# A change to a kernel

A Trainium2 kernel in Tile for eight cores. Each change is traced through the code before it is run; then its result is given, and at the end why.

## The inputs

From the reference program:

~~~python
D_MODEL = 1024
BATCH = 1
SEQ = 512
DEPTH = 2
N_META = 16
CHUNK = 128
EPS = 1e-6
SSD_HEADS = 16
SSD_HEAD_DIM = 64
SSD_INNER = SSD_HEADS * SSD_HEAD_DIM
SSD_GROUPS = 4
SSD_STATE = 128
SSD_CONV = 4
SSD_XBC = SSD_INNER + 2 * SSD_GROUPS * SSD_STATE
RET_HEADS = 4
RET_QK_DIM = 256
RET_V_DIM = 256
RET_QK_WIDTH = RET_HEADS * RET_QK_DIM
RET_WIDTH = RET_HEADS * RET_V_DIM
SB_HEADS = 16
SB_HEAD_DIM = 64
SB_WIDTH = SB_HEADS * SB_HEAD_DIM
LRU_WIDTH = 1024
LRU_BLOCKS = 8
LRU_BLOCK = LRU_WIDTH // LRU_BLOCKS
LRU_CONV = 4
LRU_C = 8.0
FFN_DIM = 2816
FFN_CONV = 3
MIX0_IN = SSD_INNER + SSD_XBC + SSD_HEADS + 2 * RET_QK_WIDTH + 2 * RET_WIDTH
MIX0_OUT = SSD_INNER + RET_WIDTH
MIX1_IN = 3 * SB_WIDTH + 2 * LRU_WIDTH
MIX1_OUT = SB_WIDTH + LRU_WIDTH
kernel_name = 'hybrid_ssd_retention_stickbreak_rglru_block'
~~~

The reference program's inputs, by name, type and shape, before any split over the cores:

~~~text
x: bfloat16 [1, 512, 1024]
meta_tokens: bfloat16 [16, 1024]
l0_mix_norm: bfloat16 [1024]
l0_w_in: bfloat16 [1024, 7184]
l0_ssd_conv_w: bfloat16 [4, 2048]
l0_ssd_conv_b: bfloat16 [2048]
l0_ssd_dt_bias: bfloat16 [16]
l0_ssd_a_log: bfloat16 [16]
l0_ssd_d: bfloat16 [16]
l0_ssd_norm: bfloat16 [1024]
l0_ret_norm: bfloat16 [1024]
l0_w_out: bfloat16 [2048, 1024]
l0_ffn_norm: bfloat16 [1024]
l0_ffn_w_in: bfloat16 [1024, 5632]
l0_ffn_conv_w: bfloat16 [3, 5632]
l0_ffn_conv_b: bfloat16 [5632]
l0_ffn_w_out: bfloat16 [2816, 1024]
l1_mix_norm: bfloat16 [1024]
l1_w_in: bfloat16 [1024, 5120]
l1_lru_conv_w: bfloat16 [4, 1024]
l1_lru_conv_b: bfloat16 [1024]
l1_lru_wa: bfloat16 [8, 128, 128]
l1_lru_ba: bfloat16 [1024]
l1_lru_wx: bfloat16 [8, 128, 128]
l1_lru_bx: bfloat16 [1024]
l1_lru_lambda: bfloat16 [1024]
l1_w_out: bfloat16 [2048, 1024]
l1_ffn_norm: bfloat16 [1024]
l1_ffn_w_in: bfloat16 [1024, 5632]
l1_ffn_conv_w: bfloat16 [3, 5632]
l1_ffn_conv_b: bfloat16 [5632]
l1_ffn_w_out: bfloat16 [2816, 1024]
final_norm: bfloat16 [1024]
~~~

## The kernel

This version passes the check below. Parts that the changes do not touch are left out, as marked.

~~~python
import math
import ml_dtypes
import numpy as np
import concourse.bass as bass
import concourse.tile as tile
from concourse import mybir
CORES = ("core_a", "core_b", "hbm")
F32 = mybir.dt.float32
BF = mybir.dt.bfloat16
HF = mybir.dt.float16
A = mybir.ActivationFunctionType
O = mybir.AluOpType
AX = mybir.AxisListType
T = 528
D = 1024
HALVES = ((0, 272), (272, 256))
CH = ((0, 16), (16, 128), (144, 128), (272, 128), (400, 128))
HCH = ((0, 1, 2), (3, 4))
FT = (128, 128, 96)
EPS = 1e-6
def input_shard_spec():
    return {
# ... lines 23 to 64 left out
class K:
    def __init__(self, tc, ins, outs):
        self.tc, self.nc, self.ins, self.out = tc, tc.nc, ins, outs[0]
        self.nsem = self.npsum = 0
    def bcast(self, dst, src, pattern="R p f -> S p R f", sem=None):
        sem = sem or self.sem()
        inc = self.cc.remote_dma_broadcast_einops(dst[:], src[:], remote_sem=sem, repeat=pattern)
        self.cc.wait_inc(sem, inc, acquire=[dst[:]])
    def sem(self):
        self.nsem += 1
        return self.cc.sems[self.nsem - 1]
    def warm(self, k):
        ps = self.psum("warm")
        for _ in range(k):
            self.nc.tensor.matmul(
                ps[:, :], self.nones[:], self.nones[:].unsqueeze(1).to_broadcast([128, 4, 128]), start=True, stop=True
            )
    def psum_turns(self, first):
        while (self.npsum - first) % 8:
            self.psum("pad")
    def psum(self, name, dt=F32):
        self.npsum += 1
        return self.pp.tile([128, 512 if dt == F32 else 1024], dt, name=name, tag="ps")
# ... lines 88 to 110 left out
    def wt(self, shape, dt, name):
        return self.wp.tile(shape, dt, name=name)
    def exchanged(self):
        wt = self.wt
        per = lambda shape, dt, name: [wt(shape(n, len(HCH[h])), dt, f"{name}{h}") for h, (_, n) in enumerate(HALVES)]
# ... lines 116 to 128 left out
    def load(self):
# ... lines 130 to 145 left out
        self.cf = wt([128, 2, 128], F32, "cf")
        nc.scalar.preload_act_table_set("exp_and_others")
        nc.sync.dma_start(self.xt[:16, 0, :], ins["meta_tokens"][:, :])
        nc.sync.dma_start(self.xt[:, 1, :], ins["x"][0, 0:128, :])
# ... lines 150 to 192 left out
        with tc.If(pid < 4) as arm:
            lo = within(pid)
            cw, cb = ins["l0_ssd_conv_w"], ins["l0_ssd_conv_b"]
            two = lambda a: a.rearrange("k (j c) -> k j c", j=2)[:, :, bass.ds(lo * 128, 128)]
            v2 = lambda r0, r1: V0[r0:r1, 256:512].rearrange("k (j c) -> k j c", j=2)
            dma(V0[0:4, 0:256], cw[:, bass.ds(lo * 256, 256)])
            dma(v2(0, 4), two(cw[:, 1024:2048]))
# ... lines 200 to 213 left out
        VF = self.VF = wt([4, 2, 2, 352], BF, "vfrows")
# ... lines 215 to 218 left out
        V = self.V = wt([11, 128], BF, "vrows")
# ... lines 220 to 244 left out
        for h in (0, 1):
            nc.gpsimd.memset(self.act[(1, 4)[h]][96:128, 0, :], 0.0)
    def wload(self, out, in_, after):
        d = self.nc.sync.dma_start(out, in_)
        if after is not None:
            self.tc.add_manual_dep(
                d.ins, after.ins.name, mybir.DependencyInfo(mybir.DependencyClass.Sync, mybir.DependencyReason.DATA)
            )
    def load_mix(self, l, after=None):
        self.wload(self.Wout[l][:], self.ins[f"l{l}_w_out"].rearrange("(kt p) c -> p kt c", p=128), after)
    def load_fin(self, l, after=None):
        fi = self.ins[f"l{l}_ffn_w_in"].rearrange("(kt p) c -> p kt c", p=128)
        for j in range(2):
            self.wload(
                self.Fin[l][:, :, j * 352 : j * 352 + 352], fi[:, :, bass.ds(self.pid * 352 + j * 2816, 352)], after
            )
    def load_fout(self, l, after=None):
        fo = self.ins[f"l{l}_ffn_w_out"].rearrange("(r f) c -> f r c", f=352)
        for i in range(3):
            self.wload(self.Fout[l][: FT[i], i * 8 : i * 8 + 8, :], fo[i * 128 : i * 128 + FT[i], :, :], after)
    def embed(self):
# ... lines 266 to 269 left out
        def norm(c):
            sz = CH[c][1]
            nc.scalar.activation(self.junk[:sz], self.xt[:sz, c, :], A.Square, accum_out=ss[:sz, c : c + 1])
            nc.vector.tensor_scalar(v[:sz, c : c + 1], ss[:sz, c : c + 1], 1.0 / D, EPS, O.mult, O.add)
            nc.gpsimd.tensor_tensor(rs[:sz, c : c + 1], v[:sz, c : c + 1], self.mhalf[:sz, 0:1], O.pow)
        self.warm(9)
        norm(0)
        norm(1)
        self.scale(0)
        turn = self.turn(0)
        norm(2)
        self.scale(1)
        norm(3)
        self.scale(2)
        norm(4)
        self.warm(3)
        self.evict(0, turn)
    def scale(self, c):
        sz = CH[c][1]
        xn = self.xns[c][:sz]
        self.nc.vector.tensor_scalar(xn, self.xt[:sz, c, :], self.rs0[:sz, c : c + 1], None, O.mult)
        self.nc.vector.tensor_tensor(xn, xn, self.g0[:sz], O.mult)
    def turn(self, c):
        nc = self.nc
        sz = CH[c][1]
        tv = self.psum("tpx", HF)[:, :].rearrange("p (k t) -> p k t", k=8)
        for k in range(8):
            nc.tensor.transpose(tv[:, k, :sz], self.xns[c][:sz, k * 128 : k * 128 + 128], self.identh[:sz, :sz])
        return tv
    def evict(self, c, tps):
        nc = self.nc
        h, lo = self.at(c)
        sz = CH[c][1]
        for g, f in enumerate((nc.scalar.copy, nc.scalar.copy if c < 2 else nc.vector.tensor_copy)):
            f(self.hT[h][:, g * 4 : g * 4 + 4, lo : lo + sz], tps[:, g * 4 : g * 4 + 4, :sz])
    def embed_rest(self, cs):
        for c in cs:
            turn = self.turn(c)
            if c == 2:
                self.scale(3)
            self.evict(c, turn)
            if c < 3:
                self.warm(1)
            if c == 2:
                self.scale(4)
    def at(self, c):
        h = c // 3
        return h, CH[c][0] - HALVES[h][0]
    def vectors0(self):
        nc = self.nc
        pv0 = self.psum("pv0", BF)
        for i in range(4):
            nc.tensor.transpose(pv0[:, i * 8 : i * 8 + 6], self.V0[:, i * 128 : i * 128 + 128], self.ident[:6, :6])
        nc.vector.tensor_copy(self.vec0[:], pv0[:, :32].rearrange("p (i k) -> p i k", i=4)[:, :, :6])
# ... lines 324 to 340 left out
    def vectors_out(self):
        nc = self.nc
        pv, to = self.pvec
        nc.vector.tensor_copy(self.vec[:, :32], pv[:, :32])
        nc.vector.tensor_copy(self.vec[:96, 32:48], pv[:96, 32:48])
        nc.vector.tensor_copy(self.vec[:, 48:59], pv[:, 64:75])
        nc.vector.tensor_copy(self.hres[:], to[:, :T])
    NORMS = ("l0_ffn_norm", "l1_mix_norm", "l1_ffn_norm")
    def scale_res(self, l, h):
        t0, n = HALVES[h]
        s = slice(t0, t0 + n)
        self.nc.vector.tensor_scalar(self.hrg[:, s], self.hres[:, s], self.vcol(self.NORMS[l]), None, O.mult)
    def build_ffn_diag(self, l, i, eng):
        m = FT[i]
        for j in (0, 1):
            for k in range(3):
                eng.tensor_scalar(
                    self.dgf[:m, i % 2 * 6 + j * 3 + k, :m], self.identh[:m, :m], self.ftap(l, j, i, k), None, O.mult
                )
    def agroup(self, h, i):
        return (2 + i, 0) if h else ((1, 0) if i == 2 else (0, i))
    def ftap(self, l, j, i, k):
        x = self.vcol_f[l, j, i] + k
        return self.vec[: FT[i], x : x + 1]
    def vcol(self, name, i=0, p=128):
        j = 48 + self.vr[name] + i
        return self.vec[:p, j : j + 1]
    def fbias(self, l, j, i):
        x = self.vcol_f[l, j, i] + 3
        return self.vec[: FT[i], x : x + 1]
# ... lines 371 to 384 left out
    def mm_in(self, ps, W, c0, m, hT, t0, n):
        for k in range(8):
            i = self.nc.tensor.matmul(ps[:m, :n], W[:, k, c0 : c0 + m], hT[:, k, t0 : t0 + n], start=k == 0, stop=k == 7)
        return i
    def l0_tiles(self, p):
        t = lambda shape, dt, name, **k: p.tile(shape, dt, name=name, **k)
        self.vec0 = self.wt([128, 4, 6], F32, "vec0")
        self.vec = self.wt([128, 48 + 11], F32, "vec")
        u = self.u = dict(
# ... lines 394 to 397 left out
            L=[t([128, 4, sz], HF, f"u_L{c}") for c, (_, sz) in enumerate(CH)],
# ... lines 399 to 410 left out
    def layer0(self):
# ... lines 412 to 430 left out
        self.scale_res(0, 1)
        self.build_ffn_diag(0, 2, nc.vector)
    def y_sq(self, c, eng=None, q=None):
        nc, t = self.nc, self.l0t
        sz = CH[c][1]
        jk = t([128, 256], BF, "yjunk", tag="yjunk", bufs=2)
        if q is None:
            q = t([128, 4], F32, "yq", tag="yq", bufs=4)[:, :]
            self.yr[c] = q
        y = self.yv[c]
        if eng is nc.vector:
            nc.vector.scalar_tensor_tensor(jk[:sz], y, 1.0, y, O.mult, O.mult, accum_out=q[:sz, 0:1])
        else:
            nc.scalar.activation(jk[:sz], y, A.Square, accum_out=q[:sz, 0:1])
    def y_pow(self, c):
        nc, q = self.nc, self.yr[c]
        sz = CH[c][1]
        nc.gpsimd.tensor_scalar(q[:sz, 1:2], q[:sz, 0:1], 1.0 / 256, EPS, O.mult, O.add)
        nc.gpsimd.tensor_tensor(q[:sz, 2:3], q[:sz, 1:2], self.mhalf[:sz, 0:1], O.pow)
        self.yr[c] = q[:sz, 2:3]
    def y_out(self, c, h, yn):
# ... lines 452 to 457 left out
        for j in range(2):
            o, i, g = self.yT[h][:, j, lo : lo + sz], pt[:, j * 128 : j * 128 + sz], self.vec0[:, j, 5:6]
            if c == 4:
                nc.vector.tensor_scalar(o, i, g, None, O.mult)
            else:
                nc.scalar.activation(o, i, A.Copy, scale=g)
    def ssd_a(self):
        tc, nc, hT, W0, u, t = self.tc, self.nc, self.hT, self.W0, self.u, self.l0t
        v0, dgs, cbuf, xbc, zs = self.vec0, u["dgs"], u["b"], u["x"], u["z"]
        S = u["s"]
# ... lines 468 to 474 left out
        def proj(hf, i):
            t0, n = HALVES[hf]
            ps = self.psum("pin")
            self.mm_in(ps, W0[i // 2], i % 2 * 128, 128, hT[hf], 0, n)
            (nc.scalar.copy if hf else nc.vector.tensor_copy)(cbuf[:, i, 3 + t0 : 3 + t0 + n], ps[:, :n])
        def ldec(c):
            t0, sz = CH[c]
# ... lines 482 to 493 left out
            for h in range(4):
                nc.scalar.activation(u["L"][c][:sz, h, :], pv[:sz, h, :sz], A.Exp, bias=ncs[:sz, c * 4 + h : c * 4 + h + 1])
        def conv(hf, i):
            t0, n = HALVES[hf]
            ps = self.psum("pcv")
            for k in range(4):
                nc.tensor.matmul(ps[:, :n], dgs[:, i * 4 + k, :], cbuf[:, i, t0 + k : t0 + k + n], start=k == 0, stop=k == 3)
            nc.scalar.activation(xbc[:, i, t0 : t0 + n], ps[:, :n], A.Silu, bias=v0[:, i, 4:5])
        self.embed_rest((1, 2))
        proj(0, 0)
        self.embed_rest((3, 4))
        nc.scalar.activation(ea[:, 0:4], self.bc4[:, 1, :], A.Exp)
        nc.scalar.preload_act_table(A.Softplus)
        proj(0, 1)
# ... lines 508 to 514 left out
        pdv = c4(pdt[:, :20])
        nc.vector.tensor_tensor(dtr[:16, 0:4], pdt[:16, 0:4], self.bc4[:16, 0, :], O.add)
        nc.vector.tensor_tensor(
            c4(dtr)[:, 1:5, :], pdv[:, 1:5, :], self.bc4[:, 0, :].unsqueeze(1).to_broadcast([128, 4, 4]), O.add
        )
        nc.scalar.activation(dt, dtr, A.Softplus)
        nc.scalar.preload_act_table_set("exp_and_others")
        nc.vector.scalar_tensor_tensor(adt[:16, 0:4], dt[:16, 0:4], -1.0, ea[:16, 0:4], O.mult, O.mult)
        nc.vector.scalar_tensor_tensor(
# ... lines 524 to 531 left out
        nc.vector.tensor_scalar(ncs, pcs[:, 0:20], -1.0, None, O.mult)
        nc.vector.tensor_tensor(dd, pcs[:, 32:52], ncs, O.add)
        nc.scalar.activation(etot, pcs[:, 32:52], A.Exp)
        nc.scalar.activation(ecs, pcs[:, 0:20], A.Exp)
        nc.scalar.activation(dst, dd, A.Exp)
        pd = self.psum("pd")
        for j in range(2):
# ... lines 539 to 545 left out
        self.vectors0()
        for i, eng in ((2, nc.vector), (3, nc.vector), (0, nc.gpsimd), (1, nc.gpsimd)):
            for k in range(4):
                eng.tensor_scalar(dgs[:, i * 4 + k, :], self.identh[:], v0[:, i, k : k + 1], None, O.mult)
        proj(0, 3)
        for c in range(2, 5):
            ldec(c)
        nc.scalar.preload_act_table_set("silu_and_others")
        for i in (2, 3, 0, 1):
            conv(0, i)
        zm, za = self.zproj, self.zgate
        s0m, s0c, s0x, s1m, s1v, s1p, s2v, s2m = self.ssd_steps()
        def s0(c):
            s0m(c)
            s0x(c)
            s0c(c)
# ... lines 562 to 592 left out
        s2v(2)
        conv(1, 2)
        conv(1, 3)
        conv(1, 0)
        s0m(3)
        s0m(4)
        conv(1, 1)
        s0c(3)
        s0c(4)
# ... lines 602 to 618 left out
        for i, e in ((1, nc.vector), (0, nc.scalar)):
            sq(3 + i, e, q[:, i : i + 1])
        nc.vector.tensor_scalar(q[:, 2:4], q[:, 0:2], 1.0 / 256, EPS, O.mult, O.add)
        nc.gpsimd.tensor_tensor(q[:, 4:6], q[:, 2:4], self.mhalf[:, 0:2], O.pow)
        for i in (0, 1):
            self.yr[3 + i] = q[:, 4 + i : 5 + i]
# ... lines 625 to 631 left out
    def zproj(self, c, ks=range(8)):
        nc = self.nc
        zps = self.zps = getattr(self, "zps", {})
        sz = CH[c][1]
        hf, lo = self.at(c)
        ps = zps[c] = zps.get(c) or self.psum("pz")
        for k in ks:
            nc.tensor.matmul(ps[:sz, :256], self.hT[hf][:, k, lo : lo + sz], self.W0[2][:, k, 0:256], start=k == 0, stop=k == 7)
    def zgate(self, c):
        sz = CH[c][1]
        self.nc.scalar.activation(self.u["z"][:sz, c, :], self.zps[c][:sz, :256], A.Silu)
    def ssd_steps(self):
        nc, u, t = self.nc, self.u, self.l0t
        xbc, zs, dgs, state, stb = u["x"], u["z"], u["dgs"], u["st"], u["stb"]
        S = u["s"]
        _, dt, _, _, etot, dst, ecs, _, _ = (S[:, i, :] for i in range(9))
        D_ = self.ssd_d = getattr(self, "ssd_d", {})
        def s0m(c):
            t0, sz = CH[c]
            sc = self.psum("psc")
            nc.tensor.matmul(sc[:sz, :sz], xbc[:, 2, t0 : t0 + sz], xbc[:, 3, t0 : t0 + sz], start=True, stop=True)
            tb = None
            if c < 4:
                tb = self.psum("ptb", HF)
                nc.tensor.transpose(tb[:sz, :128], xbc[:, 2, t0 : t0 + sz], self.identh[:, :])
            D_[c] = sc, tb
        def s0c(c):
            sz = CH[c][1]
            sc, tb = D_[c]
            xd, xw, bt, m = self.sw[c % 3]
            scs = t([128, 128], HF, "scs", tag="scs", bufs=2)
            nc.scalar.copy(scs[:sz, :sz], sc[:sz, :sz])
            if c < 4:
                nc.scalar.copy(bt[:sz], tb[:sz, :128])
            nc.vector.tensor_tensor(
                m[:sz, :, :sz], scs[:sz, :sz].unsqueeze(1).to_broadcast([sz, 4, sz]), u["L"][c][:sz], O.mult
            )
        def s0x(c):
            t0, sz = CH[c]
            tpp = self.psum("ptx", HF)
            for i in (0, 1):
                nc.tensor.transpose(tpp[:sz, i * 128 : i * 128 + 128], xbc[:, i, t0 : t0 + sz], self.identh[:, :])
            xd, xw, bt, m = self.sw[c % 3]
            r3 = lambda a: a[:sz].rearrange("p (h e) -> p h e", h=4)
            b4 = lambda a: a[:sz, c * 4 : c * 4 + 4].unsqueeze(2).to_broadcast([sz, 4, 64])
            nc.vector.tensor_tensor(r3(xd), tpp[:sz, 0:256].rearrange("p (h e) -> p h e", h=4), b4(dt), O.mult)
            if c < 4:
                (nc.gpsimd if c < 3 else nc.vector).tensor_tensor(r3(xw), r3(xd), b4(dst), O.mult)
        def s1m(c):
            t0, sz = CH[c]
# ... lines 682 to 699 left out
        def s1v(c):
# ... lines 701 to 704 left out
            if c < 4:
                pst = D_[c][-2]
                if c == 0:
                    nc.vector.tensor_copy(stb[:], pst[:, :256])
                    nc.vector.tensor_copy(state[:], pst[:, :256])
                else:
                    nc.vector.tensor_tensor(stb[:], state[:], pst[:, :256], O.add)
            y = t([128, 256], F32, "y", tag="y", bufs=3)
            if c == 3:
                yi = t([128, 256], F32, "yi")
                nc.vector.tensor_tensor(r3(y[:]), r3(py[:, 256:512]), b4(ecs), O.mult)
                nc.scalar.copy(yi[:], py[:, 0:256])
                nc.gpsimd.tensor_tensor(y[:], y[:], yi[:], O.add)
                nc.gpsimd.tensor_tensor(y[:], y[:], zs[:, c, :], O.mult)
            elif c:
                nc.vector.tensor_tensor(r3(y[:sz]), r3(py[:sz, 256:512]), b4(ecs[:sz]), O.mult)
                nc.vector.tensor_tensor(y[:sz], y[:sz], py[:sz, 0:256], O.add)
                nc.vector.tensor_tensor(y[:sz], y[:sz], zs[:sz, c, :], O.mult)
            else:
                nc.vector.tensor_tensor(y[:sz], py[:sz, 0:256], zs[:sz, c, :], O.mult)
            if c in (1, 2):
                nc.vector.tensor_tensor(state[:], state[:], pst[:, :256], O.add)
            self.yv[c] = y[:sz]
        def s1p(c):
            e4 = etot[:, c * 4 + 4 : c * 4 + 8].unsqueeze(2).to_broadcast([128, 4, 64])
            st3 = state[:].rearrange("p (h e) -> p h e", h=4)
            nc.gpsimd.tensor_tensor(st3, st3, e4, O.mult)
        def s2v(c):
            sz = CH[c][1]
            yn = D_[c] = t([128, 256], HF, "yn", tag="yn", bufs=2)
            nc.vector.tensor_scalar(yn[:sz], self.yv[c], self.yr[c], None, O.mult)
        def s2m(c):
            self.y_out(c, 0 if c < 3 else 1, D_[c])
        return s0m, s0c, s0x, s1m, s1v, s1p, s2v, s2m
    def ret_a(self):
# ... lines 740 to 742 left out
        def qkproj(hf, i):
            t0, n = HALVES[hf]
            ps = self.psum("pqk")
            self.mm_in(ps, W0[i // 2], i % 2 * 128, 128, hT[hf], 0, n)
            nc.scalar.copy(qk[:, i, t0 : t0 + n], ps[:, :n])
        def rotate(hf, b):
            t0, n = HALVES[hf]
            s = slice(t0, t0 + n)
            x1, x2 = qk[:, b, s], qk[:, b + 1, s]
            a1, a2, a3, a4 = (t([128, 272], F32, f"a{i}", tag=f"ra{i}", bufs=1) for i in range(4))
            nc.vector.tensor_tensor(a1[:, :n], x1, cos[:, s], O.mult)
            nc.vector.tensor_tensor(a2[:, :n], x2, sin[:, s], O.mult)
            nc.vector.tensor_tensor(rt[:, b, s], a1[:, :n], a2[:, :n], O.subtract)
            nc.vector.tensor_tensor(a3[:, :n], x1, sin[:, s], O.mult)
            nc.vector.tensor_tensor(a4[:, :n], x2, cos[:, s], O.mult)
            nc.vector.tensor_tensor(rt[:, b + 1, s], a3[:, :n], a4[:, :n], O.add)
        def vg(c):
            sz = CH[c][1]
            hf, lo = self.at(c)
            ps = self.psum("pvg")
            for k in range(8):
                nc.tensor.matmul(ps[:sz, :512], hT[hf][:, k, lo : lo + sz], W0[2][:, k, :], start=k == 0, stop=k == 7)
            vf = t([128, 256], F32, "vf", tag="vf", bufs=2)
            vm = t([128, 1], F32, "vm", tag="vm", bufs=2)
            nc.scalar.activation(vf[:sz], ps[:sz, :256], A.Copy, accum_out=vm[:sz])
            nc.scalar.activation(gs[:sz, c, :], ps[:sz, 256:512], A.Silu)
            nc.vector.tensor_scalar(vm[:sz], vm[:sz], -1.0 / 256, None, O.mult)
            nc.vector.tensor_scalar(vt[:sz, c, :], vf[:sz], vm[:sz, 0:1], None, O.add)
        self.embed_rest((1, 2))
        for i in range(4):
# ... lines 773 to 775 left out
            if i % 2:
                rotate(0, i - 1)
        nc.scalar.preload_act_table_set("silu_and_others")
        for c in range(3):
            vg(c)
        P = self.ret_scores(0)
# ... lines 782 to 794 left out
    def ret_scores(self, hf):
# ... lines 796 to 799 left out
        P = []
# ... lines 801 to 830 left out
    def ret_fin(self, hf, c):
        sz = CH[c][1]
        yn = self.l0t([128, 256], HF, "yn", tag="yn", bufs=2)
        self.nc.vector.scalar_tensor_tensor(yn[:sz], self.yv[c], self.yr[c], self.u["z"][:sz, c, :], O.mult, O.mult)
        self.y_out(c, hf, yn)
    def ret_b(self):
        for o in self.ret_out(1, self.ret_scores(1)):
            self.ret_fin(1, o)
    def finish_1(self, l, h, ps):
        nc = self.nc
        t0, n = HALVES[h]
        s = slice(t0, t0 + n)
        nc.vector.scalar_tensor_tensor(
            self.hs_[h][:], ps[:, :n], self.vcol(self.NORMS[l]), self.hrg[:, s], O.mult, O.add
        )
        self.bcast(self.hg[h], self.hs_[h])
        nc.vector.tensor_tensor(self.hres[:, s], ps[:, :n], self.hres[:, s], O.add)
        sq = self.tp.tile([128, 272], BF, name="hsq", tag="hsq")
        nc.scalar.activation(sq[:, :n], self.hres[:, s], A.Square, scale=D**-0.5)
        return sq
    def finish_2(self, l, h, sq):
        nc = self.nc
        t0 = HALVES[h][0]
        pss = self.psum("phs")
        for i, c in enumerate(HCH[h]):
            lo = CH[c][0] - t0
            nc.tensor.matmul(pss[:, i : i + 1], sq[:, lo : lo + 128], self.ones[:, :], start=True, stop=True)
        nc.vector.tensor_scalar(self.ss[h][:], pss[:, : len(HCH[h])], EPS / 8, None, O.add)
        self.bcast(self.sg[h], self.ss[h])
        if l < 2:
            self.scale_res(l + 1, h)
    def finish(self, l, mm, mid=None):
        g = mm(0)
        next(g)
        if mid:
            mid()
        q0 = self.finish_1(l, 0, next(g))
        g = mm(1)
        if l == 0:
            self.warm(4)
        next(g)
        self.finish_2(l, 0, q0)
        q1 = self.finish_1(l, 1, next(g))
        self.later = lambda: self.finish_2(l, 1, q1)
    def start_h(self, l, h):
        nc = self.nc
        nch = len(HCH[h])
        s = self.tp.tile([128, 3], F32, name="hsum", tag="hsum")
        r = self.tp.tile([128, 3], F32, name="hr", tag="hr")
        nc.vector.tensor_reduce(s[:, :nch], self.sg[h][:].rearrange("p r c -> p c r"), AX.X, O.add)
        nc.gpsimd.tensor_tensor(r[:, :nch], s[:, :nch], self.mhalf[:, :nch], O.pow)
        return r
    def start_rb(self, h, r):
        nc = self.nc
        n = HALVES[h][1]
        bc = self.rbc(h, r, "h")
        rb = self.tp.tile([128, 272], F32, name="rb", tag="rb")
        nc.scalar.copy(rb[:, :n], bc[:, :n])
        return rb
    def mix_out(self, l):
        nc = self.nc
        def mm(h):
            n = HALVES[h][1]
            ps = self.psum("pmo")
            for i in range(16):
                r, j = i // 2, i % 2
                kt = r * 2 + j if l == 0 else j * 8 + r
                nc.tensor.matmul(ps[:, :n], self.Wout[l][:, kt, :], self.yg[h][:, r, j, :], start=i == 0, stop=i == 15)
                if i == 9:
                    yield
            yield ps
        self.finish(2 * l, mm)
    def ffn(self, l):
        tc, nc = self.tc, self.nc
        dg = self.dgf
        with tc.sbuf_pool(name=f"ffn{l}", bufs=1) as p:
            t = lambda shape, dt, name, **k: p.tile(shape, dt, name=name, **k)
            ub = t([128, 6, 2 + T], HF, f"ub{l}")
            nc.vector.memset(ub[:, :, 0:2], 0.0)
            act, ag = self.act, self.ag
            def gate(h, i, g, u, ubias):
                n, m = HALVES[h][1], FT[i]
                x, y = self.agroup(h, i)
                a = act[x][:, y, :]
                sg = t([128, 272], HF, "sgate", tag="sgate", bufs=2)
                if ubias is None:
                    nc.scalar.activation(sg[:m, :n], g, A.Silu)
                else:
                    nc.scalar.activation(sg[:m, :n], g, A.Silu, bias=self.fbias(l, 0, i))
                def mul():
                    if ubias is None:
                        nc.vector.tensor_tensor(a[:m], u, sg[:m, :n], O.mult)
                    else:
                        nc.vector.scalar_tensor_tensor(a[:m], u, ubias, sg[:m, :n], O.add, O.mult)
                    if (x, y) != (0, 0):
                        self.bcast(ag[x], act[x], pattern="R p j f -> S p R j f")
                return mul
            def conv_pe(h, i):
                t0, n = HALVES[h]
                m = FT[i]
                pc = []
                for j in (0, 1):
                    ps = self.psum("pfc")
                    x = j * 3 + i
                    for k in range(3):
                        nc.tensor.matmul(
                            ps[:m, :n], dg[:m, i % 2 * 6 + j * 3 + k, :m], ub[:m, x, t0 + k : t0 + k + n], start=k == 0, stop=k == 2
                        )
                    pc.append(ps)
                return gate(h, i, pc[0][:m, :n], pc[1][:m, :n], self.fbias(l, 1, i))
            def conv_v(h, i, between):
                t0, n = HALVES[h]
                m = FT[i]
                cv = []
                for j in (0, 1):
                    x = j * 3 + i
                    c = t([128, 272], F32, "fcv", tag="fcv", bufs=4)
                    nc.scalar.activation(
                        c[:m, :n], ub[:m, x, t0 : t0 + n], A.Identity, scale=self.ftap(l, j, i, 0), bias=self.fbias(l, j, i)
                    )
                    cv.append(c[:m, :n])
                between()
                for k in (1, 2):
                    for j in (0, 1):
                        x = j * 3 + i
                        nc.vector.scalar_tensor_tensor(
                            cv[j], ub[:m, x, t0 + k : t0 + k + n], self.ftap(l, j, i, k), cv[j], O.mult, O.add
                        )
                return gate(h, i, cv[0], cv[1], None)
            nc.scalar.preload_act_table_set("silu_and_others")
            pend = None
            mul = lambda: None
            rs = {0: self.start_h(2 * l, 0)}
            if l == 0:
                self.build_ffn_diag(0, 1, nc.gpsimd)
            for h, (t0, n) in enumerate(HALVES):
                rb = None
                for i in range(3):
                    m = FT[i]
                    held = []
                    for j in (0, 1):
                        ps = self.psum("pfi")
                        self.mm_in(ps, self.Fin[l], j * 352 + i * 128, m, self.hg[h], 0, n)
                        held.append((j, ps))
                        if pend and (h, i, j) == (1, 2, 0):
                            mul = conv_pe(*pend)
                            pend = None
                    if (h, i) == (1, 2):
                        mul()
                        mul = lambda: None
                    if rb is None:
                        rb = self.start_rb(h, rs[h])
                        if h == 0:
                            self.later()
                    for j, ps in held:
                        nc.vector.tensor_tensor(ub[:m, j * 3 + i, 2 + t0 : 2 + t0 + n], ps[:m, :n], rb[:m, :n], O.mult)
                    if pend:
                        mul = conv_pe(*pend)
                        pend = None
                    if i == 0 or (h, i) == (0, 1):
                        mul = conv_v(h, i, mul)
                    else:
                        mul()
                        mul = lambda: None
                        pend = (h, i)
                    if h == 0 and i == 0:
                        rs[1] = self.start_h(2 * l, 1)
            def mm(h):
                n = HALVES[h][1]
                ps = self.psum("pfo")
                for i in range(24):
                    j, r = i // 8, i % 8
                    m = FT[j]
                    nc.tensor.matmul(
                        ps[:, :n], self.Fout[l][:m, i, :], ag[self.agroup(h, j)[0]][:m, r, self.agroup(h, j)[1], :], start=i == 0, stop=i == 23
                    )
                    if i == 14:
                        yield
                yield ps
            def tok0(c):
                ps = self.psum("pft")
                t0 = CH[c][0]
                nc.tensor.matmul(ps[:, :128], self.hres[:, t0 : t0 + 128], self.identf, start=True, stop=False)
                return ps
            def tok(c, ps, i):
                h = c // 3
                lo = CH[c][0] - HALVES[h][0]
                j, r = i // 8, i % 8
                m = FT[j]
                nc.tensor.matmul(
                    ps[:, :128], ag[self.agroup(h, j)[0]][:m, r, self.agroup(h, j)[1], lo : lo + 128], self.Fout[l][:m, i, :], start=False, stop=i == 23
                )
            if l == 0:
                self.finish(1, mm, lambda: conv_pe(*pend)())
            else:
                self.final(p, tok0, tok, lambda: conv_pe(*pend)())
    def layer1(self):
        tc, nc, W1 = self.tc, self.nc, self.W1
        with tc.sbuf_pool(name="l1", bufs=1) as p:
            t = lambda shape, dt, name, **k: p.tile(shape, dt, name=name, **k)
            kl = t([128, 1], F32, "kl")
            nc.scalar.activation(kl[:], self.vcol("l1_lru_lambda"), A.Softplus, scale=-1.0)
            nc.vector.tensor_scalar(kl[:], kl[:], -4.0, None, O.mult)
            hb = t([128, 2], F32, "hb")
            for i, nm in enumerate(("l1_lru_ba", "l1_lru_bx")):
                nc.vector.tensor_scalar(hb[:, i : i + 1], self.vcol(nm), 0.5, None, O.mult)
            nc.scalar.preload_act_table_set("gelu_apprx_tanh_and_others")
            qT, kT, vv = self.ux[:, 0:2, :], self.ux[:, 2, :], self.udgs[:, 0:5, :]
            nc.gpsimd.memset(qT, 0.0)
            fl = self.udgs[:].rearrange("p a b -> p (a b)")
            xb = fl[:, 640 : 640 + 3 + T]
            xcgl = [fl[:, 1200 + i * 272 : 1472 + i * 272] for i in range(4)]
            nc.vector.memset(xb[:, 0:3], 0.0)
            hs = t([128, T], F32, "hscan")
            X = [{}, {}]
            def tt(h, name, dt=F32):
                X[h][name] = x = t([128, 272], dt, f"{name}{h}")
                return x
            span = lambda h: slice(HALVES[h][0], HALVES[h][0] + HALVES[h][1])
            def mm(h, name, c0):
                ps = self.psum(name)
                return ps, self.mm_in(ps, W1, c0, 128, self.hg[h], HALVES[h][0] - HALVES[h][0], HALVES[h][1])
            def ev_x(h, px, rb):
                t0, n = HALVES[h]
                nc.vector.tensor_tensor(xb[:, 3 + t0 : 3 + t0 + n], px[:, :n], rb[:, :n], O.mult)
            def ev_g(h, pg, rb):
                n = HALVES[h][1]
                gt = tt(h, "gt")
                nc.vector.tensor_tensor(gt[:, :n], pg[:, :n], rb[:, :n], O.mult)
            def ev_q(h, pq, rb):
                n = HALVES[h][1]
                for e in range(2):
                    q = slice(e * 64, e * 64 + 64)
                    nc.vector.scalar_tensor_tensor(qT[q, e, span(h)], pq[q, :n], 0.125, rb[q, :n], O.mult, O.mult)
            def ev_k(h, pk, rb):
                n = HALVES[h][1]
                nc.vector.tensor_tensor(kT[:, span(h)], pk[:, :n], rb[:, :n], O.mult)
            def conv(h):
                t0, n = HALVES[h]
                xf, xc = tt(h, "xf"), xcgl[h]
                X[h]["xc"] = xc
                nc.vector.tensor_scalar(
                    xf[:, :n], xb[:, t0 : t0 + n], self.vcol("lcw", 0), self.vcol("l1_lru_conv_b"), O.mult, O.add
                )
                for k in range(1, 4):
                    nc.vector.scalar_tensor_tensor(
                        (xf if k < 3 else xc)[:, :n], xb[:, t0 + k : t0 + k + n], self.vcol("lcw", k), xf[:, :n], O.mult, O.add
                    )
            def gates(h):
                n = HALVES[h][1]
                for i, nm in enumerate(("tr", "ti")):
                    d = tt(h, nm)
                    ps = self.psum("pri")
                    nc.tensor.matmul(ps[:, :n], self.wax[:, i, :], X[h]["xc"][:, :n], start=True, stop=True)
                    nc.scalar.activation(d[:, :n], ps[:, :n], A.Tanh, scale=0.5, bias=hb[:, i : i + 1])
                th = tt(h, "th")
                nc.scalar.activation(th[:, :n], X[h]["tr"][:, :n], A.Tanh, scale=kl[:], bias=kl[:])
                gl = X[h]["gl"] = xcgl[2 + h]
                nc.scalar.activation(gl[:, :n], X[h]["gt"][:, :n], A.Gelu_apprx_tanh)
            def ix(h):
                n = HALVES[h][1]
                ti = X[h]["ti"]
                nc.vector.scalar_tensor_tensor(ti[:, :n], ti[:, :n], 1.0, X[h]["xc"][:, :n], O.add, O.mult)
            def values(h, r):
                t0 = HALVES[h][0]
                for i, c in enumerate(HCH[h]):
                    c0, sz = CH[c]
                    ps = self.psum("pvv")
                    for k in range(8):
                        nc.tensor.matmul(
                            ps[:sz, :128], self.hg[h][:, k, c0 - t0 : c0 - t0 + sz], W1[:, k, 256:384], start=k == 0, stop=k == 7
                        )
                    nc.vector.tensor_scalar(vv[:sz, c, :], ps[:sz, :128], r[:sz, i : i + 1], None, O.mult)
            def tiles_of(h):
                t0, n = HALVES[h]
                tiles = []
                for c in range(HCH[h][-1] + 1):
                    if c == 0 and h == 0:
                        tiles += [(0, 0, 16), (0, 16, 272)]
                    else:
                        tiles.append((c, max(CH[c][0], t0), t0 + n))
                return tiles
            def zmm(c, q0, q1, ps, stop):
                c0, sz = CH[c]
                w = q1 - q0
                v = ps[:, : 2 * w].rearrange("p (e l) -> p e l", e=2)
                diag = c0 == q0
                nc.tensor.matmul(v[:sz], kT[:, c0 : c0 + sz], qT[:, :, q0:q1], start=True, stop=stop and not diag)
                if diag:
                    nc.tensor.matmul(
                        v[:sz, :, :sz], self.ident[:sz, :sz],
                        self.neg_strict[:sz, :sz].unsqueeze(1).to_broadcast([sz, 2, sz]), start=False, stop=stop,
                    )
                return v
            def softplus(h):
                tiles = tiles_of(h)
                sps = X[h]["sp"] = [None] * len(tiles)
                sums = X[h]["sums"] = [None] * len(tiles)
                acc = None
                for x in reversed(range(len(tiles))):
                    c, q0, q1 = tiles[x]
                    sz = CH[c][1]
                    v = zmm(c, q0, q1, self.psum("pz1"), True)
                    sp = sps[x] = t([128, 2, q1 - q0], HF, f"sp{h}{c}{q0}")
                    nc.scalar.activation(sp[:sz], v[:sz], A.Softplus)
                    if c == 0 and q1 == 16:
                        continue
                    sums[x] = acc
                    if c == 0:
                        continue
                    if acc is None:
                        acc = (sp, q0, q1)
                    else:
                        a, a0, a1 = acc
                        b = t([128, 2, q1 - q0], HF, f"ssp{h}{c}{q0}")
                        if a0 > q0:
                            nc.gpsimd.tensor_copy(b[:, :, : a0 - q0], sp[:, :, : a0 - q0])
                        nc.vector.tensor_tensor(b[:, :, a0 - q0 :], sp[:, :, a0 - q0 :], a[:], O.add)
                        acc = (b, q0, q1)
            def pv(h, po, xs):
                tiles, ws = tiles_of(h), X[h]["ws"]
                t0 = HALVES[h][0]
                for x in xs:
                    c, q0, q1 = tiles[x]
                    sz = CH[c][1]
                    for e in range(2):
                        nc.tensor.matmul(
                            po[e * 64 : e * 64 + 64, q0 - t0 : q1 - t0], vv[:sz, c, e * 64 : e * 64 + 64], ws[x][:sz, e, :],
                            start=c == 0, stop=(c == HCH[h][-1]) or (c == 0 and q1 == 16),
                        )
            def weight(h, x):
                c, q0, q1 = tiles_of(h)[x]
                sp, acc = X[h]["sp"][x], X[h]["sums"][x]
                c0, sz = CH[c]
                v = zmm(c, q0, q1, self.psum("pz2"), False)
                if acc:
                    a, a0, a1 = acc
                    nc.tensor.matmul(v[:sz, :, a0 - q0 : a1 - q0], self.nones[:, :sz], a[:], start=False, stop=False)
                nc.tensor.matmul(v[:sz], self.ntri[:sz, :sz], sp[:sz], start=False, stop=True)
                w = t([128, 2, q1 - q0], HF, f"wexp{h}{x}")
                nc.scalar.activation(w[:sz], v[:sz], A.Exp)
                X[h].setdefault("ws", []).append(w)
            def lru1(h):
                n = HALVES[h][1]
                av, a2 = tt(h, "av"), tt(h, "a2")
                nc.scalar.activation(av[:, :n], X[h]["tr"][:, :n], A.Exp, scale=kl[:], bias=kl[:])
                nc.vector.tensor_tensor(a2[:, :n], av[:, :n], av[:, :n], O.mult)
                nc.vector.scalar_tensor_tensor(a2[:, :n], a2[:, :n], 1.0, X[h]["th"][:, :n], O.add, O.mult)
                nc.vector.tensor_scalar(a2[:, :n], a2[:, :n], -1.0, 1e-38, O.mult, O.max)
            def lru2(h):
                n = HALVES[h][1]
                a2 = X[h]["a2"]
                sb = tt(h, "sb")
                nc.scalar.activation(a2[:, :n], a2[:, :n], A.Ln)
                nc.scalar.activation(sb[:, :n], a2[:, :n], A.Exp, scale=0.5)
            def lru3(h):
                t0, n = HALVES[h]
                s = slice(t0, t0 + n)
                sb, x = X[h]["sb"], X[h]
                nc.vector.scalar_tensor_tensor(sb[:, :n], x["ti"][:, :n], 0.5, sb[:, :n], O.mult, O.mult)
                nc.vector.tensor_tensor_scan(
                    hs[:, s], x["av"][:, :n], sb[:, :n], 0.0 if h == 0 else hs[:, t0 - 1 : t0], O.mult, O.add
                )
                nc.vector.tensor_tensor(self.yT[h][:, 1, :], hs[:, s], x["gl"][:, :n], O.mult)
            px0, _ = mm(0, "pxr", 512)
            self.later()
            r0 = self.start_h(1, 0)
            pg0, _ = mm(0, "pgt", 384)
            pk0, _ = mm(0, "pk", 128)
            px1, done = mm(1, "pxr", 512)
            self.load_mix(1, done)
            self.load_fin(1, done)
            self.load_fout(1, done)
            rb0 = self.start_rb(0, r0)
            ev_x(0, px0, rb0)
            r1 = self.start_h(1, 1)
            conv(0)
            ev_g(0, pg0, rb0)
            ev_k(0, pk0, rb0)
            pq0, _ = mm(0, "pq", 0)
            pg1, _ = mm(1, "pgt", 384)
            rb1 = self.start_rb(1, r1)
            ev_q(0, pq0, rb0)
            ev_x(1, px1, rb1)
            conv(1)
            ev_g(1, pg1, rb1)
            gates(0)
            pq1, _ = mm(1, "pq", 0)
            pk1, _ = mm(1, "pk", 128)
            gates(1)
            ev_k(1, pk1, rb1)
            ev_q(1, pq1, rb1)
            softplus(0)
            values(0, r0)
            ix(0)
            ix(1)
            softplus(1)
            values(1, r1)
            self.build_ffn_diag(1, 2, nc.gpsimd)
            self.build_ffn_diag(1, 1, nc.gpsimd)
            nc.scalar.preload_act_table_set("natural_log_exp_and_others")
            lru1(0)
            lru1(1)
            weight(0, 0)
            weight(0, 1)
            lru2(0)
            weight(0, 2)
            weight(0, 3)
            lru3(0)
            weight(1, 0)
            weight(1, 1)
            po = self.psum("ppo")
            pv(0, po, range(4))
            nc.vector.tensor_copy(self.yT[0][:, 0, :], po[:, : HALVES[0][1]])
            self.bcast(self.yg[0], self.yT[0], pattern="R p j f -> S p R j f")
            lru2(1)
            lru3(1)
            for x in (2, 3, 4):
                weight(1, x)
            po = self.psum("ppo")
            pv(1, po, range(5))
            self.warm(5)
            nc.vector.tensor_copy(self.yT[1][:, 0, :], po[:, : HALVES[1][1]])
            self.bcast(self.yg[1], self.yT[1], pattern="R p j f -> S p R j f")
    def final(self, p, tok0, tok, mid):
        nc = self.nc
        t = lambda shape, dt, name, **k: p.tile(shape, dt, name=name, **k)
        def send(x, pss):
            snd, sss = self.fsnd[x], self.fsss[x]
            for i, ps in enumerate(pss):
                junk = t([128, 128], BF, "fjunk", tag="fjunk", bufs=2)
                nc.scalar.activation(junk[:], ps[:, :128], A.Square, accum_out=sss[:, i : i + 1])
            for i, ps in enumerate(pss):
                nc.vector.tensor_tensor(snd[:, i * 128 : i * 128 + 128], ps[:, :128], self.gfin[:], O.mult)
            self.bcast(self.frss[x], sss)
            self.bcast(self.frcv[x], snd)
        def scale(x):
            n = 2 if x == 0 else 1
            s = t([128, 2], F32, "fsum", tag="fsum", bufs=2)
            r = t([128, 2], F32, f"frs{x}")
            nc.vector.tensor_reduce(s[:, :n], self.frss[x][:, :, :n].rearrange("p r c -> p c r"), AX.X, O.add)
            nc.vector.tensor_scalar(s[:, :n], s[:, :n], 1.0 / D, EPS, O.mult, O.add)
            nc.gpsimd.tensor_tensor(r[:, :n], s[:, :n], self.mhalf[:, :n], O.pow)
            return r
        def store(c, x, i, r):
            o = t([128, 8, 128], BF, "fo", tag="fo", bufs=4)
            nc.vector.tensor_scalar(o[:], self.frcv[x][:, :, i * 128 : i * 128 + 128], r[:, i : i + 1], None, O.mult)
            x0 = CH[c][0] - 16
            nc.sync.dma_start(self.out[0, x0 : x0 + 128, :], o[:].rearrange("p r d -> p (r d)"))
        p1, p2 = tok0(1), tok0(2)
        for i in range(24):
            if i == 15:
                mid()
            tok(1, p1, i)
            tok(2, p2, i)
        p3, p4 = tok0(3), tok0(4)
        send(0, (p1, p2))
        for i in range(24):
            tok(3, p3, i)
        r0 = scale(0)
        send(1, (p3,))
        store(1, 0, 0, r0)
        store(2, 0, 1, r0)
        for i in range(24):
            tok(4, p4, i)
        send(2, (p4,))
        r1, r2 = scale(1), scale(2)
        store(3, 1, 0, r1)
        store(4, 2, 0, r2)
def kernel(tc: tile.TileContext, ins: dict, outs: list) -> None:
    K(tc, ins, outs).run()
~~~

## The check

Each version is built for the chip and then run in the instruction-level simulator with its race detector on. The run must end, and the outputs must be finite and agree with the reference within bounds. A version can fail by a data race, a semaphore race, a deadlock, NaN or inf, wrong values, a read of memory that it has not written, or a refusal by the build. The simulator fills memory that was never written with NaN and refuses most reads of bytes that still belong to an earlier tile. Tile gives a tile its slot at its first write; tiles of one tag take their slots in the order in which the code first writes them, while other ready work may be reordered; a deadlock over slots is found when the kernel is built.

## Change 1, to the kernel above

~~~diff
--- before.py
+++ after.py
@@ -1034,7 +1034,7 @@
             hb = t([128, 2], F32, "hb")
             for i, nm in enumerate(("l1_lru_ba", "l1_lru_bx")):
                 nc.vector.tensor_scalar(hb[:, i : i + 1], self.vcol(nm), 0.5, None, O.mult)
-            nc.scalar.preload_act_table_set("gelu_apprx_tanh_and_others")
+            nc.scalar.preload_act_table_set("exp_and_others")
             qT, kT, vv = self.ux[:, 0:2, :], self.ux[:, 2, :], self.udgs[:, 0:5, :]
             nc.gpsimd.memset(qT, 0.0)
             fl = self.udgs[:].rearrange("p a b -> p (a b)")
@@ -1073,9 +1073,11 @@
                     xf[:, :n], xb[:, t0 : t0 + n], self.vcol("lcw", 0), self.vcol("l1_lru_conv_b"), O.mult, O.add
                 )
                 for k in range(1, 4):
+                    yield
                     nc.vector.scalar_tensor_tensor(
                         (xf if k < 3 else xc)[:, :n], xb[:, t0 + k : t0 + k + n], self.vcol("lcw", k), xf[:, :n], O.mult, O.add
                     )
+                yield
             def gates(h):
                 n = HALVES[h][1]
                 for i, nm in enumerate(("tr", "ti")):
@@ -1083,10 +1085,22 @@
                     ps = self.psum("pri")
                     nc.tensor.matmul(ps[:, :n], self.wax[:, i, :], X[h]["xc"][:, :n], start=True, stop=True)
                     nc.scalar.activation(d[:, :n], ps[:, :n], A.Tanh, scale=0.5, bias=hb[:, i : i + 1])
-                th = tt(h, "th")
-                nc.scalar.activation(th[:, :n], X[h]["tr"][:, :n], A.Tanh, scale=kl[:], bias=kl[:])
+                for nm, f in (("th", A.Tanh), ("av", A.Exp)):
+                    nc.scalar.activation(tt(h, nm)[:, :n], X[h]["tr"][:, :n], f, scale=kl[:], bias=kl[:])
+            def gelu1(h):
+                n = HALVES[h][1]
+                ga, gt = tt(h, "ga"), X[h]["gt"]
+                nc.gpsimd.tensor_tensor(ga[:, :n], gt[:, :n], gt[:, :n], O.mult)
+                nc.gpsimd.tensor_scalar(ga[:, :n], ga[:, :n], 0.044715, 1.0, O.mult, O.add)
+                nc.gpsimd.tensor_tensor(ga[:, :n], ga[:, :n], gt[:, :n], O.mult)
+            def gelu2(h):
+                n = HALVES[h][1]
+                ga = X[h]["ga"]
+                nc.scalar.activation(ga[:, :n], ga[:, :n], A.Tanh, scale=math.sqrt(2 / math.pi))
+            def gelu3(h):
+                n = HALVES[h][1]
                 gl = X[h]["gl"] = xcgl[2 + h]
-                nc.scalar.activation(gl[:, :n], X[h]["gt"][:, :n], A.Gelu_apprx_tanh)
+                nc.vector.scalar_tensor_tensor(gl[:, :n], X[h]["ga"][:, :n], 1.0, X[h]["gt"][:, :n], O.add, O.mult)
             def ix(h):
                 n = HALVES[h][1]
                 ti = X[h]["ti"]
@@ -1172,8 +1186,8 @@
                 X[h].setdefault("ws", []).append(w)
             def lru1(h):
                 n = HALVES[h][1]
-                av, a2 = tt(h, "av"), tt(h, "a2")
-                nc.scalar.activation(av[:, :n], X[h]["tr"][:, :n], A.Exp, scale=kl[:], bias=kl[:])
+                av, a2 = X[h]["av"], X[h]["xf"]
+                X[h]["a2"] = a2
                 nc.vector.tensor_tensor(a2[:, :n], av[:, :n], av[:, :n], O.mult)
                 nc.vector.scalar_tensor_tensor(a2[:, :n], a2[:, :n], 1.0, X[h]["th"][:, :n], O.add, O.mult)
                 nc.vector.tensor_scalar(a2[:, :n], a2[:, :n], -1.0, 1e-38, O.mult, O.max)
@@ -1187,7 +1201,7 @@
                 t0, n = HALVES[h]
                 s = slice(t0, t0 + n)
                 sb, x = X[h]["sb"], X[h]
-                nc.vector.scalar_tensor_tensor(sb[:, :n], x["ti"][:, :n], 0.5, sb[:, :n], O.mult, O.mult)
+                nc.vector.scalar_tensor_tensor(sb[:, :n], x["ti"][:, :n], 0.25, sb[:, :n], O.mult, O.mult)
                 nc.vector.tensor_tensor_scan(
                     hs[:, s], x["av"][:, :n], sb[:, :n], 0.0 if h == 0 else hs[:, t0 - 1 : t0], O.mult, O.add
                 )
@@ -1197,61 +1211,70 @@
             r0 = self.start_h(1, 0)
             pg0, _ = mm(0, "pgt", 384)
             pk0, _ = mm(0, "pk", 128)
+            rb0 = self.start_rb(0, r0)
+            r1 = self.start_h(1, 1)
             px1, done = mm(1, "pxr", 512)
             self.load_mix(1, done)
             self.load_fin(1, done)
             self.load_fout(1, done)
-            rb0 = self.start_rb(0, r0)
             ev_x(0, px0, rb0)
-            r1 = self.start_h(1, 1)
-            conv(0)
+            c = conv(0)
+            next(c)
+            next(c)
+            next(c)
+            next(c)
+            rb1 = self.start_rb(1, r1)
+            pg1, _ = mm(1, "pgt", 384)
+            ev_x(1, px1, rb1)
             ev_g(0, pg0, rb0)
-            ev_k(0, pk0, rb0)
+            c = conv(1)
+            next(c)
+            next(c)
+            ev_g(1, pg1, rb1)
+            next(c)
+            next(c)
+            gelu1(0)
             pq0, _ = mm(0, "pq", 0)
-            pg1, _ = mm(1, "pgt", 384)
-            rb1 = self.start_rb(1, r1)
-            ev_q(0, pq0, rb0)
-            ev_x(1, px1, rb1)
-            conv(1)
-            ev_g(1, pg1, rb1)
             gates(0)
+            gelu1(1)
             pq1, _ = mm(1, "pq", 0)
             pk1, _ = mm(1, "pk", 128)
+            ev_k(0, pk0, rb0)
             gates(1)
+            gelu2(0)
+            gelu2(1)
+            ev_q(0, pq0, rb0)
             ev_k(1, pk1, rb1)
             ev_q(1, pq1, rb1)
+            for h in (0, 1):
+                lru1(h)
+                ix(h)
+                gelu3(h)
             softplus(0)
             values(0, r0)
-            ix(0)
-            ix(1)
+            values(1, r1)
             softplus(1)
-            values(1, r1)
-            self.build_ffn_diag(1, 2, nc.gpsimd)
-            self.build_ffn_diag(1, 1, nc.gpsimd)
             nc.scalar.preload_act_table_set("natural_log_exp_and_others")
-            lru1(0)
-            lru1(1)
-            weight(0, 0)
-            weight(0, 1)
             lru2(0)
-            weight(0, 2)
-            weight(0, 3)
             lru3(0)
+            for x in range(4):
+                weight(0, x)
             weight(1, 0)
-            weight(1, 1)
             po = self.psum("ppo")
             pv(0, po, range(4))
             nc.vector.tensor_copy(self.yT[0][:, 0, :], po[:, : HALVES[0][1]])
             self.bcast(self.yg[0], self.yT[0], pattern="R p j f -> S p R j f")
             lru2(1)
             lru3(1)
-            for x in (2, 3, 4):
+            for x in range(1, 5):
                 weight(1, x)
             po = self.psum("ppo")
             pv(1, po, range(5))
             self.warm(5)
             nc.vector.tensor_copy(self.yT[1][:, 0, :], po[:, : HALVES[1][1]])
             self.bcast(self.yg[1], self.yT[1], pattern="R p j f -> S p R j f")
+            self.build_ffn_diag(1, 2, nc.vector)
+            self.build_ffn_diag(1, 1, nc.vector)
     def final(self, p, tok0, tok, mid):
         nc = self.nc
         t = lambda shape, dt, name, **k: p.tile(shape, dt, name=name, **k)
~~~

### Trace

1. The diff in order.
   - The table preload becomes `"exp_and_others"`.
   - `conv` becomes a generator with one `yield` before each of k=1..3 and one at the end.
   - `gates` produces `th` and `av`, and its gelu is removed.
   - `gelu1`/`gelu2`/`gelu3` are new. They use tile `ga{h}` (F32, [128,272]), `gt`, and `xcgl[2+h]`.
   - `lru1` takes `av` from `X` and reuses `xf` as `a2`.
   - `lru3` uses 0.25 in place of 0.5.
   - The body is reordered: `start_rb`/`start_h`, the `ps` turns, `values(1)` before `softplus(1)`, weights, and the ffn diagonals last and on the Vector engine.

2. Does every `conv` run to its end? The first `next` runs the `tensor_scalar` and stops at k=1. The second runs k=1, the third k=2, and the fourth runs k=3, which writes `xc`, and stops at the last `yield`. `conv(0)` gets four. `conv(1)` gets two, then `ev_g(1)`, then two more. Both finish before `gates`, and `X[h]["xc"]` is set on the first `next`. No `next` meets StopIteration.

3. Bytes read by `conv`. `conv(0)` at k=3 reads xb columns 3..274, which `ev_x(0)` wrote; at k=0 it reads 0..271, with 0..2 from the memset. `conv(1)` reads 272..530; `ev_x(0)` wrote up to 274 and `ev_x(1)` 275..530. `ev_x(1)` is traced before `conv(1)` starts. All are written first.

4. Reuse of `xf`. Its last reader is the k=3 instruction writing `xc`. `lru1` writes it afterwards as `a2` on the same engine, and Tile orders that overwrite. `lru2` reads `X[h]["a2"]`, set by `lru1`. Both tiles are F32 [128,272], so the two `ga` tiles replace the two `a2` tiles at 1088 bytes each: no growth.

5. Arithmetic. `ga` goes gt², then 0.044715·gt²+1, then times gt, giving gt+0.044715·gt³. `gelu2` takes tanh(√(2/π)·ga). `gelu3` gives (ga+1)·gt, twice the tanh gelu. In `lru3` the input term is halved (0.25 for 0.5). The scan is linear and the second half starts from `hs[:, t0 - 1 : t0]`, which is also halved, so `hs` is exactly half and the product with `gl` is unchanged. `av` keeps its scale and bias `kl`, and the (a²+1)·th formula stays.

6. Names before reads. `gt0` and `gt1` come from `ev_g`, traced before `gelu1(0)` and `gelu1(1)`. `ga` is written by `gelu1`, read and rewritten by `gelu2`, and read by `gelu3`. `tr`, `ti`, `th` and `av` come from `gates`, ahead of the `lru1`/`ix`/`gelu3` loop. `gl` is set before `lru3`. `math` is imported. The outer `h` and `c` do not disturb the nested functions, whose own `h` and `c` are parameters or locals.

7. Operand rules. `gelu1` runs on GpSimd with SBUF tiles only, so the Trainium skill's ban on PSUM for that engine is not met. `tensor_scalar` with two immediates also stands on GpSimd in `y_pow`. `gelu3` and the diagonals use SBUF and per-partition scalars on the Vector engine, a form `build_ffn_diag(0, 2, nc.vector)` already has.

8. Activation tables. The Trainium skill lists exp and tanh together in `exp_and_others`, so the gates, `av` and `gelu2` fit that set. Softplus is outside the listed functions. The skill says a back-end pass puts a load before every activation that needs one; the preload line names a set to be loaded early. Nothing in the values depends on it.

9. Overlap in `fl`. `vv` covers 0..639, `xb` 640..1170, and `xcgl` starts at 1200; `xcgl[2]` is 1744..2015 and `xcgl[3]` 2016..2287. `gelu3` writes the ranges the old gelu wrote. Disjoint.

10. Can the `tp` tags deadlock? The order of first writes of "hsum", "hr" and "rb" is still 0 then 1. In the old text `r0` lived until `values(0, r0)`, after `rb1` was needed. With one "hr" slot, `r1` would wait on a `pvv` bank whose turn follows tiles needing `r1`. The pool must therefore give at least two, and "rb" names no own count, so `rb0` and `rb1` can live together. The later `ev_g(0)`, `ev_k(0)`, `ev_q(0)` do not block `rb1`.

11. PSUM turns. `psum_turns` pads modulo 8, so eight slots are taken. `rbc` is left out; assume one turn each: 1 px0, 2 phs, 3 pg0, 4 pk0, 5 rb0, 6 px1, 7 rb1, 8 pg1, 9 pq0, 10-11 pri, 12 pq1, 13 pk1, 14-15 pri, 16 pz1.
   By turns 9 and 11, `ev_x(0)` and `ev_g(0)` are already traced. `ev_k(0)`, which releases pk0, is traced after the pq1 matmul. Is that a cycle? `ev_k(0)` needs only pk0 and `rb0`, both earlier, and runs on the Vector engine, whose preceding work ends at `ev_g(1)` and `conv(1)`; none needs turn 12. It is ready work.
   With two turns per `rbc`, the result is the same. The pz1 matmuls read `qT` and so need `ev_q(0)`, which needs pq0 and `rb0`. No cycle.

12. Weights and `po`. `weight(0, 0..3)` append in order, and `weight(1, 0)` then 1..4 likewise, so `ws[x]` matches its tile. `sp` and `sums` exist from `softplus`, and `vv` from `values`, before `pv`. The start flags within `po` keep their sequence.

13. Remote buffers. Broadcast order remains the later `sg`, then `yg[0]`, then `yg[1]`, so the semaphores keep their sequence. A peer rewrites `hg[0]` only after receiving this core's `yg[0]`, which depends on px0, pg0, pk0, pq0 and `values(0)`, the readers of `hg[0]`. The same chain holds `hg[1]` behind `yg[1]`. Moving `start_h(1, 1)` earlier still follows `self.later()`.

14. Diagonals. `dgf` slots 0..5 and 6..11 are rewritten for layer 1 before `ffn(1)` is traced, and their readers in `ffn(0)` are earlier. Tile orders both sides. The later position removes no needed write.

15. Weighing. No place led to a failure. The riskiest new order is `ev_k(0)` traced after the pq1 matmul; `nc.vector.tensor_tensor(kT[:, span(h)], pk[:, :n], rb[:, :n], O.mult)` closes it, since its inputs all precede that turn. The remaining risk is the unseen `rbc` and pool sizes. The forecast is a pass.

Verdict before the run: it passes the check (chance of passing: 86 in 100).

### Result

The version passed the check.

## Why change 1 passed

A near version was refused by the build:

~~~text
ValueError: Not enough space for pool "l1" with 39.375 kb per partition, max_allocated=0 in MemoryType.SB. There was 38.53125 kb per partition left
Pool allocated at kernel.py:1029
~~~

From that version to this one:

~~~diff
--- before.py
+++ after.py
@@ -1091,8 +1091,5 @@
                 n = HALVES[h][1]
                 ga, gt = tt(h, "ga"), X[h]["gt"]
-                if h == 0:
-                    nc.gpsimd.tensor_tensor(ga[:, :n], gt[:, :n], gt[:, :n], O.mult)
-                else:
-                    nc.scalar.activation(ga[:, :n], gt[:, :n], A.Square)
+                nc.gpsimd.tensor_tensor(ga[:, :n], gt[:, :n], gt[:, :n], O.mult)
                 nc.gpsimd.tensor_scalar(ga[:, :n], ga[:, :n], 0.044715, 1.0, O.mult, O.add)
                 nc.gpsimd.tensor_tensor(ga[:, :n], ga[:, :n], gt[:, :n], O.mult)
@@ -1190,5 +1187,6 @@
             def lru1(h):
                 n = HALVES[h][1]
-                av, a2 = X[h]["av"], tt(h, "a2")
+                av, a2 = X[h]["av"], X[h]["xf"]
+                X[h]["a2"] = a2
                 nc.vector.tensor_tensor(a2[:, :n], av[:, :n], av[:, :n], O.mult)
                 nc.vector.scalar_tensor_tensor(a2[:, :n], a2[:, :n], 1.0, X[h]["th"][:, :n], O.add, O.mult)
@@ -1214,37 +1212,37 @@
             pg0, _ = mm(0, "pgt", 384)
             pk0, _ = mm(0, "pk", 128)
+            rb0 = self.start_rb(0, r0)
+            r1 = self.start_h(1, 1)
             px1, done = mm(1, "pxr", 512)
             self.load_mix(1, done)
             self.load_fin(1, done)
             self.load_fout(1, done)
-            rb0 = self.start_rb(0, r0)
             ev_x(0, px0, rb0)
-            r1 = self.start_h(1, 1)
             c = conv(0)
             next(c)
-            ev_g(0, pg0, rb0)
-            next(c)
-            ev_k(0, pk0, rb0)
             next(c)
             next(c)
-            pq0, _ = mm(0, "pq", 0)
+            next(c)
+            rb1 = self.start_rb(1, r1)
             pg1, _ = mm(1, "pgt", 384)
-            rb1 = self.start_rb(1, r1)
-            gelu1(0)
             ev_x(1, px1, rb1)
+            ev_g(0, pg0, rb0)
             c = conv(1)
+            next(c)
             next(c)
             ev_g(1, pg1, rb1)
             next(c)
+            next(c)
+            gelu1(0)
+            pq0, _ = mm(0, "pq", 0)
             gates(0)
             gelu1(1)
-            ev_q(0, pq0, rb0)
-            next(c)
-            next(c)
             pq1, _ = mm(1, "pq", 0)
             pk1, _ = mm(1, "pk", 128)
+            ev_k(0, pk0, rb0)
             gates(1)
             gelu2(0)
             gelu2(1)
+            ev_q(0, pq0, rb0)
             ev_k(1, pk1, rb1)
             ev_q(1, pq1, rb1)
~~~

The tightest place is the "l1" pool. The message gives 39.375 KiB wanted and 38.53125 KiB left, so the near version missed by 0.84375 KiB, or 864 bytes.

The printed tiles reproduce that request. `tt` tiles are [128, 272] F32, 1088 bytes each. The near version has nine names per half (`xf`, `gt`, `tr`, `ti`, `th`, `av`, `ga`, `a2`, `sb`), so 18 tiles and 19584 bytes. `hscan` adds 2112. The `sp`, `ssp` and `wexp` tiles add 7232, 4096 and 7232. `kl` and `hb`, taken as 32 bytes each, add 64. The sum is 40320 bytes, exactly 39.375 KiB.

This version writes `av, a2 = X[h]["av"], X[h]["xf"]` and `X[h]["a2"] = a2`. That removes two tiles, 2176 bytes, leaving 38144 bytes or 37.25 KiB, which fits by 1.28125 KiB if the same space is left. The kernel before the change also had eight names per half.

The reuse is sound: the last reader of `xf` is the k=3 step of `conv`, which writes `xc`, and `lru1` is traced later on the same engine, with Tile tracking the overwrite. `lru2` finds the tile through `X[h]["a2"]`. The limit comes from the message, the sizes from the code.

On a chip. No chip run of this version is shown, and a pass in the simulator leaves that open.

The trace in hindsight. The forecast was right. Step 4 decided it: it saw that the two `ga` tiles replace the two `a2` tiles at 1088 bytes each, and closed the overwrite of `xf`. It formed no pool total, so it did not show that the margin was only 1.28125 KiB. Step 7 has one slip, without effect: `gelu3` takes the immediate 1.0 in a `scalar_tensor_tensor`, the form `ix` already has, and not a per-partition scalar as in `build_ffn_diag`.

Step 11 assumed a turn count for the left-out `rbc`, and step 10 inferred the slots of the `tp` pool, whose creation is not printed. The pass settles that the build finds no slot cycle in this order; it does not confirm the assumed turn numbers.

To carry over. When a change adds a named tile per half to a nearly full pool, total the pool in bytes and check that an equal tile is given up, and that any reused tile's last reader comes before its new write.
